# Regrouping the tail of the wide products into three parts, filler transposes on the tensor engine after it, and new positions for the modulation work inside a tile body

A Trainium2 kernel in raw Bass, reviewed for correctness before it was run.

## The reference

~~~python
import jax, jax.numpy as jnp
from jax import lax
import numpy as np
D_MODEL = 2048
BATCH = 1
SEQ = 256
DEPTH = 2
N_A_LAYERS = DEPTH // 2
N_B_LAYERS = DEPTH - N_A_LAYERS
GLA_HEADS = 4
GLA_QK_DIM = D_MODEL // 2
GLA_V_DIM = D_MODEL
GLA_DK = GLA_QK_DIM // GLA_HEADS
GLA_DV = GLA_V_DIM // GLA_HEADS
GLA_GATE_RANK = 16
GLA_GATE_TAU = 16.0
GLA_CHUNK = 64
GLA_IN_DIM = 2 * GLA_QK_DIM + 2 * GLA_V_DIM + GLA_GATE_RANK
SB_HEADS = 16
SB_HEAD_DIM = D_MODEL // SB_HEADS
SB_DIM = SB_HEADS * SB_HEAD_DIM
SB_Q_BLOCK = 128
D_FF = 4 * D_MODEL
N_MOD = 6
DEEPNORM_ALPHA = (2.0 * DEPTH) ** 0.25
DEEPNORM_BETA = (8.0 * DEPTH) ** -0.25
LN_EPS = 1e-5
RMS_EPS = 1e-5
kernel_name = "yoco_gla_stickbreaking_deepnorm_adaln"
def layer_norm(x, g, b):
    xf = x.astype(jnp.float32)
    mu = jnp.mean(xf, axis=-1, keepdims=True)
    xc = xf - mu
    var = jnp.mean(xc * xc, axis=-1, keepdims=True)
    return (xc * lax.rsqrt(var + LN_EPS) * g.astype(jnp.float32) + b.astype(jnp.float32)).astype(x.dtype)
def gla_mixer(h, w_in, w_gate_up, b_gate, norm_g, w_out):
    B, T, _ = h.shape
    n_chunks = T // GLA_CHUNK
    proj = h @ w_in
    q, k, v, r, gl = jnp.split(
        proj, [GLA_QK_DIM, 2 * GLA_QK_DIM, 2 * GLA_QK_DIM + GLA_V_DIM, 2 * GLA_QK_DIM + 2 * GLA_V_DIM], axis=-1)
    log_a = jax.nn.log_sigmoid((gl @ w_gate_up + b_gate).astype(jnp.float32)) / GLA_GATE_TAU
    def to_chunks(t, d):
        return t.astype(jnp.float32).reshape(B, n_chunks, GLA_CHUNK, GLA_HEADS, d).transpose(0, 3, 1, 2, 4)
    qc = to_chunks(q, GLA_DK) * (GLA_DK ** -0.5)
    kc = to_chunks(k, GLA_DK)
    vc = to_chunks(v, GLA_DV)
    bc = jnp.cumsum(to_chunks(log_a, GLA_DK), axis=3)
    b_last = bc[:, :, :, -1:, :]
    q_dec = qc * jnp.exp(bc)
    k_intra = kc * jnp.exp(-bc)
    k_state = kc * jnp.exp(b_last - bc)
    chunk_decay = jnp.exp(b_last[:, :, :, 0, :])
    causal = jnp.tril(jnp.ones((GLA_CHUNK, GLA_CHUNK), dtype=jnp.float32))
    scores = jnp.einsum('bhncd,bhnsd->bhncs', q_dec, k_intra) * causal
    o_intra = jnp.einsum('bhncs,bhnse->bhnce', scores, vc)
    def step(state, xs):
        qd, ks, vv, dec = xs
        o = jnp.einsum('bhcd,bhde->bhce', qd, state)
        state = state * dec[..., None] + jnp.einsum('bhcd,bhce->bhde', ks, vv)
        return state, o
    xs = (jnp.moveaxis(q_dec, 2, 0), jnp.moveaxis(k_state, 2, 0),
          jnp.moveaxis(vc, 2, 0), jnp.moveaxis(chunk_decay, 2, 0))
    s0 = jnp.zeros((B, GLA_HEADS, GLA_DK, GLA_DV), jnp.float32)
    _, o_inter = lax.scan(step, s0, xs)
    o = o_intra + jnp.moveaxis(o_inter, 0, 2)
    o = o.transpose(0, 2, 3, 1, 4).reshape(B, T, GLA_HEADS, GLA_DV)
    o = o * lax.rsqrt(jnp.mean(o * o, axis=-1, keepdims=True) + RMS_EPS) * norm_g.astype(jnp.float32)
    o = o.reshape(B, T, GLA_V_DIM) * jax.nn.silu(r.astype(jnp.float32))
    return o.astype(h.dtype) @ w_out
def shared_kv(x, cs, kv_ada_w, kv_ada_b, w_kv):
    B, T, _ = x.shape
    mod = (cs @ kv_ada_w + kv_ada_b)[:, None, :]
    shift, scale = jnp.split(mod, 2, axis=-1)
    kv = (x * (1.0 + scale) + shift) @ w_kv
    k, v = jnp.split(kv, 2, axis=-1)
    return (k.reshape(B, T, SB_HEADS, SB_HEAD_DIM), v.reshape(B, T, SB_HEADS, SB_HEAD_DIM))
def stick_breaking_attention(q, k, v):
    B, T, H, dh = q.shape
    nb = T // SB_Q_BLOCK
    qf = (q.astype(jnp.float32) * (dh ** -0.5)).reshape(B, nb, SB_Q_BLOCK, H, dh).transpose(1, 0, 3, 2, 4)
    kf = k.astype(jnp.float32).transpose(0, 2, 1, 3)
    vf = v.astype(jnp.float32).transpose(0, 2, 1, 3)
    k_pos = jnp.arange(T)
    def block(args):
        qb, start = args
        q_pos = start + jnp.arange(SB_Q_BLOCK)
        mask = k_pos[None, :] < q_pos[:, None]
        z = jnp.einsum('bhqd,bhkd->bhqk', qb, kf)
        log_beta = jax.nn.log_sigmoid(z)
        log_not = jnp.where(mask, log_beta - z, 0.0)
        later = lax.cumsum(log_not, axis=3, reverse=True) - log_not
        a = jnp.where(mask, jnp.exp(log_beta + later), 0.0)
        return jnp.einsum('bhqk,bhkd->bhqd', a, vf)
    starts = jnp.arange(nb) * SB_Q_BLOCK
    o = lax.map(block, (qf, starts))
    return o.transpose(1, 0, 3, 2, 4).reshape(B, T, H * dh).astype(q.dtype)
def sb_mixer(h, k, v, w_q, w_out):
    B, T, _ = h.shape
    q = (h @ w_q).reshape(B, T, SB_HEADS, SB_HEAD_DIM)
    return stick_breaking_attention(q, k, v) @ w_out
def sq_relu_mlp(h, w1, b1, w2, b2):
    u = jax.nn.relu(h @ w1 + b1)
    return (u * u) @ w2 + b2
def setup_inputs(seed: int = 0) -> dict:
    key = jax.random.key(seed)
    ks = jax.random.split(key, 24)
    def nrm(k, shape, std):
        return jax.random.normal(k, shape, jnp.float32) * std
    d = D_MODEL
    gla_col_scale = jnp.concatenate([
        jnp.ones((2 * GLA_QK_DIM,), jnp.float32),
        jnp.full((GLA_V_DIM,), DEEPNORM_BETA, jnp.float32),
        jnp.ones((GLA_V_DIM + GLA_GATE_RANK,), jnp.float32)])
    kv_col_scale = jnp.concatenate([
        jnp.ones((SB_DIM,), jnp.float32), jnp.full((SB_DIM,), DEEPNORM_BETA, jnp.float32)])
    return {
        "x": nrm(ks[0], (BATCH, SEQ, d), 1.0),
        "c": nrm(ks[1], (BATCH, d), 1.0),
        "ada_w": nrm(ks[2], (DEPTH, d, N_MOD * d), 0.1 * d ** -0.5),
        "ada_b": nrm(ks[3], (DEPTH, N_MOD * d), 0.01),
        "ln_g": 1.0 + nrm(ks[4], (DEPTH, 2, d), 0.02),
        "ln_b": nrm(ks[5], (DEPTH, 2, d), 0.02),
        "gla_w_in": nrm(ks[6], (N_A_LAYERS, d, GLA_IN_DIM), d ** -0.5) * gla_col_scale,
        "gla_w_gate_up": nrm(ks[7], (N_A_LAYERS, GLA_GATE_RANK, GLA_QK_DIM), GLA_GATE_RANK ** -0.5),
        "gla_b_gate": nrm(ks[8], (N_A_LAYERS, GLA_QK_DIM), 0.5),
        "gla_norm_g": 1.0 + nrm(ks[9], (N_A_LAYERS, GLA_DV), 0.02),
        "gla_w_out": nrm(ks[10], (N_A_LAYERS, GLA_V_DIM, d), DEEPNORM_BETA * GLA_V_DIM ** -0.5),
        "kv_ada_w": nrm(ks[11], (d, 2 * d), 0.1 * d ** -0.5),
        "kv_ada_b": nrm(ks[12], (2 * d,), 0.01),
        "w_kv": nrm(ks[13], (d, 2 * SB_DIM), d ** -0.5) * kv_col_scale,
        "sb_w_q": nrm(ks[14], (N_B_LAYERS, d, SB_DIM), d ** -0.5),
        "sb_w_out": nrm(ks[15], (N_B_LAYERS, SB_DIM, d), DEEPNORM_BETA * SB_DIM ** -0.5),
        "mlp_w1": nrm(ks[16], (DEPTH, d, D_FF), d ** -0.5),
        "mlp_b1": nrm(ks[17], (DEPTH, D_FF), 0.02),
        "mlp_w2": nrm(ks[18], (DEPTH, D_FF, d), DEEPNORM_BETA * D_FF ** -0.5),
        "mlp_b2": nrm(ks[19], (DEPTH, d), 0.02),
    }
def reference(x, c, ada_w, ada_b, ln_g, ln_b, gla_w_in, gla_w_gate_up, gla_b_gate, gla_norm_g,
              gla_w_out, kv_ada_w, kv_ada_b, w_kv, sb_w_q, sb_w_out, mlp_w1, mlp_b1, mlp_w2, mlp_b2):
    cs = jax.nn.silu(c)
    k_shared = None
    v_shared = None
    for l in range(DEPTH):
        mod = (cs @ ada_w[l] + ada_b[l])[:, None, :]
        sh_a, sc_a, g_a, sh_m, sc_m, g_m = jnp.split(mod, N_MOD, axis=-1)
        h = x * (1.0 + sc_a) + sh_a
        if l < N_A_LAYERS:
            y = gla_mixer(h, gla_w_in[l], gla_w_gate_up[l], gla_b_gate[l], gla_norm_g[l], gla_w_out[l])
        else:
            if k_shared is None:
                k_shared, v_shared = shared_kv(x, cs, kv_ada_w, kv_ada_b, w_kv)
            j = l - N_A_LAYERS
            y = sb_mixer(h, k_shared, v_shared, sb_w_q[j], sb_w_out[j])
        x = layer_norm(DEEPNORM_ALPHA * x + (1.0 + g_a) * y, ln_g[l, 0], ln_b[l, 0])
        h = x * (1.0 + sc_m) + sh_m
        y = sq_relu_mlp(h, mlp_w1[l], mlp_b1[l], mlp_w2[l], mlp_b2[l])
        x = layer_norm(DEEPNORM_ALPHA * x + (1.0 + g_m) * y, ln_g[l, 1], ln_b[l, 1])
    return x
_drawn_inputs = setup_inputs
def setup_inputs(seed=0):
    import zlib
    import numpy as np
    out = dict(_drawn_inputs(seed))
    spreads = {}
    factors = {'ada_b': 4.379,
     'gla_norm_g': 25.36,
     'kv_ada_w': 4.094,
     'kv_ada_b': 25.624,
     'mlp_b1': 4.353,
     'mlp_b2': 2.965}
    for name, (base, spread) in spreads.items():
        noise = np.random.default_rng([zlib.crc32(name.encode()), seed]).standard_normal(out[name].shape)
        drawn = base * np.exp(spread * noise) if base else spread * noise
        out[name] = __import__('jax').numpy.asarray(drawn.astype(out[name].dtype))
    for name, factor in factors.items():
        out[name] = (out[name] * factor).astype(out[name].dtype)
    return out
~~~

## The kernel before

This version passed the check below.

Parts that the change does not touch are left out, as marked.

~~~python
import concourse.bass as bass
import numpy as np
from concourse import mybir
from collections import defaultdict
from contextlib import ExitStack
P = 128
D = 2048
SEQ = 256
TOK = SEQ // P
KT = D // P
FF = 4 * D
RANK = 16
TAU = 16.0
CHUNK = 64
NCH = SEQ // CHUNK
GLA_H = 4
GLA_DK = D // 2 // GLA_H
GLA_DV = D // GLA_H
GJ = D // 2 // P
SB_H = 16
DH = D // SB_H
ALPHA = 4.0 ** 0.25
EPS = 1e-5
TW = 1024
SW = 512
ST = 8
BODY = 16
RING = 4
_sizes = [("lead", 24), ("gq1", 8), ("gv", 32), ("gr", 32), ("go", 32),
          ("u0", 128), ("d0", 128), ("aq", 32), ("ak", 32), ("av", 32), ("ao", 32),
          ("u1", 128), ("d1", 128)]
T0 = {}
_at = 0
for _n, _s in _sizes:
    T0[_n] = _at
    _at += _s
N_TILES = _at
MODS = ["lead", "lead", "g_a0", "sh_m0", "sc_m0", "g_m0", "sh_k", "sc_k", "sh_a1", "sc_a1",
        "g_a1", "sh_m1", "sc_m1", "g_m1"]
MOD = {n: KT * i for i, n in enumerate(MODS)}
N_MODT = KT * len(MODS)
LEAD, LEAD_BUFS = 2 * KT, 8
LEAD_MODS = 4
LEAD_TILES = 3
MOD_AT = {8: tuple(range(1, 16, 2)), 6: (1, 4, 6, 9, 12, 14), 4: (1, 5, 9, 13), 2: (6, 14), 0: ()}
SCHEDULE = [("gv", 0, 4, 8), ("go", 0, 2, 6), ("u0", 0, 8, 6), ("d0", 0, 4, 6), ("d0", 64, 1, 2), ("d0", 80, 3, 6),
            ("aq", 0, 4, 6), ("av", 0, 2, 2), ("ao", 0, 2, 4), ("u1", 0, 4, 4), ("u1", 64, 12, 0)]
HALF_BODY, HALF_BODY_MODS = 8, 4
PLAN = {T0["gq1"]: (LEAD, HALF_BODY_MODS)}
_a = LEAD + HALF_BODY_MODS
for _n, _off, _bodies, _per in SCHEDULE:
    for _b in range(_bodies):
        PLAN[T0[_n] + _off + BODY * _b] = (_a, _per)
        _a += _per
assert _a == N_MODT
U0 = {"gv": 4, "gr": 8, "u0": 12, "aq": 28, "ak": 32, "av": 36, "u1": 40}
S0 = {"u0": 4, "aq": 20, "ak": 24, "u1": 28}
N_GLA_TURNED = 4
H_GLA, H_GLAO, H_M0, H_Q, H_KV, H_M1 = range(6)
PAIRS = KT // 2
Z_AT = [T0["ak"] + 15 + 6 * p for p in range(SB_H // 2)]
HEAD_AT = [T0["av"] + 8 * (p // 2) + 12 + p % 2 for p in range(SB_H // 2)]
HEAD_SPLIT_AT = [T0["av"] + 28 + p for p in range(4)] + [T0["ao"] + i for i in (1, 2, 9, 10)]
GLAO_AT = [T0["gr"] + i for i in (24, 25, 26, 27, 31)] + [T0["go"] + i for i in (0, 7, 8)]
PRE = 2
def build_kernel(nc, tiles, mods, c_t, x_rows, mod_b, ln_t, b1_t, bg_t, w_gl, wgu, normg, ln_rows, b2_rows, out):
    F32, F32R, BF16 = mybir.dt.float32, mybir.dt.float32r, mybir.dt.bfloat16
    ACT, ALU = mybir.ActivationFunctionType, mybir.AluOpType
    ctx = ExitStack()
    with ctx:
        def sb(name, shape, dt=F32):
            return ctx.enter_context(nc.sbuf_tensor(name, shape, dt))
        def sem(name):
            return ctx.enter_context(nc.semaphore(name))
        raw = sb("raw", [P, RING, TW])
        w_hi = sb("w_hi", [P, RING, TW], F32R)
        w_lo = sb("w_lo", [P, RING, TW], F32R)
        mod_w = sb("mod_w", [P, 2, D])
        cs = sb("cs", [P, D])
        X = sb("X", [P, TOK, D])
        h_hi = sb("h_hi", [P, KT, SEQ], F32R)
        h_lo = sb("h_lo", [P, KT, SEQ], F32R)
        R = sb("R", [P, 8 * D])
        G = sb("G", [P, D])
        S = sb("S", [P, D])
        ident = sb("ident", [P, P])
        ones = sb("ones", [P, P])
        neg_ones = sb("neg_ones", [P, P])
# ... lines 89 to 99 left out
        c_col = sb("c_col", [P, 2, KT])
        stats = sb("stats", [P, TOK, 4, 6])
        mv = sb("mv", [P, TOK, 2])
        rstd = sb("rstd", [P, 8])
        ssq = sb("ssq", [P, 8])
        eps = sb("eps", [P, 1])
        ps = ctx.enter_context(nc.psum_tensor("ps", [P, 8, 512], F32))
# ... lines 107 to 109 left out
        KK = [R[:, kk_at[n]:kk_at[n + 1]].rearrange("p (j t) -> p j t", j=GJ) for n in range(NCH)]
        bc_f, tmp_f = R[:, 4 * D:5 * D], R[:, 5 * D:6 * D]
        reset_f, wgu_f = R[:, 3 * D:4 * D], R[0:RANK, 2 * D:2 * D + D // 2]
        SC = R[:, kk_at[NCH]:kk_at[NCH] + D].rearrange("p (h s t) -> p h s t", h=GLA_H, s=TOK)
        o_junk = R[:, 8 * D - GLA_DV:8 * D]
        normg_sb = R[:, kk_at[NCH] + D:kk_at[NCH] + D + GLA_DV]
        gV = R[:, 0:2 * D].rearrange("p (a d) -> p a d", a=TOK)
        gR = R[:, 2 * D:4 * D].rearrange("p (a d) -> p a d", a=TOK)
        gO = R[:, 4 * D:6 * D].rearrange("p (a d) -> p a d", a=TOK)
        glT = S[0:RANK, TW:TW + SEQ]
        xT = R[:, 0:2 * D].rearrange("p (k t) -> p k t", k=KT)
# ... lines 121 to 123 left out
        kT = R[:, 0:2 * D].rearrange("p (h t) -> p h t", h=SB_H)
        aV = R[:, 2 * D:4 * D].rearrange("p (a d) -> p a d", a=TOK)
        qT = R[:, 4 * D:6 * D].rearrange("p (h t) -> p h t", h=SB_H)
        ZW = SEQ + P
# ... lines 128 to 132 left out
        lead_bufs = [mod_w[:, 0, :], mod_w[:, 1, :], *(R[:, i * D:(i + 1) * D] for i in range(4, 8)), G[:], S[:]]
        raw_loaded = [sem(f"raw_loaded{i}") for i in range(RING)]
        mod_loaded = [sem(f"mod_loaded{i}") for i in range(2)]
        c_loaded, x_loaded, setup_loaded = sem("c_loaded"), sem("x_loaded"), sem("setup_loaded")
        ln_loaded, b2_loaded, out_stored = sem("ln_loaded"), sem("b2_loaded"), sem("out_stored")
        lead_loaded = [sem(f"lead_loaded{i}") for i in range(LEAD_BUFS)]
        consts_made, sc_cleared, normg_loaded = sem("consts_made"), sem("sc_cleared"), sem("normg_loaded")
        c_diag, c_spread, diag_made = sem("c_diag"), sem("c_spread"), sem("diag_made")
        mod_b_loaded, gl_loaded = sem("mod_b_loaded"), sem("gl_loaded")
        xt_copied, lead_coef, gl_done = sem("xt_copied"), sem("lead_coef"), sem("gl_done")
        hi_ready, lo_ready, tile_used, mod_done = sem("hi_ready"), sem("lo_ready"), sem("tile_used"), sem("mod_done")
        c_ln, c_log, c_sig, cs_ready = sem("c_ln"), sem("c_log"), sem("c_sig"), sem("cs_ready")
        coef_ready, xn_ready, x_updated = sem("coef_ready"), sem("xn_ready"), sem("x_updated")
        h_turned, h_full, h_hi_ready, h_lo_ready = (sem(n) for n in ("h_turned", "h_full", "h_hi_ready", "h_lo_ready"))
        rows_copied, blocks_turned = sem("rows_copied"), sem("blocks_turned")
        turned_act, turned_dve, squared = sem("turned_act"), sem("turned_dve"), sem("squared")
        src_hi, src_lo = sem("src_hi"), sem("src_lo")
        g_diag, g_summed, g_copied = sem("g_diag"), sem("g_summed"), sem("g_copied")
        var_ready, rstd_ready = sem("var_ready"), sem("rstd_ready")
        act_step, dve_step = sem("act_step"), sem("dve_step")
        gl_copied, gate_done, gate_sum = sem("gl_copied"), sem("gate_done"), sem("gate_sum")
        gate_ln, bc_ready, decay_ready = sem("gate_ln"), sem("bc_ready"), sem("decay_ready")
        qk_ready, scores_done, scores_copied, scores_masked = (
            sem("qk_ready"), sem("scores_done"), sem("scores_copied"), sem("scores_masked"))
        r_ln, r_log, r_sig, quarter_done = sem("r_ln"), sem("r_log"), sem("r_sig"), sem("quarter_done")
        o_done, o_copied, r_gated, o_rstd, o_ready = (
            sem("o_done"), sem("o_copied"), sem("r_gated"), sem("o_rstd"), sem("o_ready"))
        z_done, z_ln, sp_ready, later_done, logit_ready, a_exp, head_done, head_kept, head_hi, head_lo = (
            sem(n) for n in ("z_done", "z_ln", "sp_ready", "later_done", "logit_ready", "a_exp",
                             "head_done", "head_kept", "head_hi", "head_lo"))
        block = ctx.enter_context(nc.Block())
        def h_bank(occ, pr):
            return {H_GLAO: 6 + pr % 2, H_KV: 4 + pr % 2}.get(occ, 4 + pr % 4)
        HALF_AT = {2 * i: i for i in range(HALF_BODY_MODS)}
        def mod_positions(per_body):
            return {j: i for i, j in enumerate(MOD_AT[per_body])}
        @block.sync
        def _(sp):
            sp.dma_start(c_col[:, 0, :], c_t).then_inc(c_loaded, 16)
            sp.dma_start(mod_bt[:], mod_b).then_inc(mod_b_loaded, 16)
            def load_tile(t, slot, first=False):
                if not first:
                    sp.wait_ge(lo_ready, t - RING + 1)
                sp.dma_start(raw[:, slot, :], tiles[bass.ds(t, 1), :, :].rearrange("a p n -> p (a n)"))\
                  .then_inc(raw_loaded[slot], 16)
            def load_mod(a, slot, first=False):
# ... lines 179 to 195 left out
            for pr in range(PAIRS):
                for i in range(LEAD_MODS):
                    load_lead(LEAD_MODS * pr + i)
                    if pr == 0 and i == 0:
                        sp.dma_start(X[:], x_rows).then_inc(x_loaded, 16)
                        sp.dma_start(gl_w, w_gl).then_inc(gl_loaded, 16)
# ... lines 202 to 205 left out
            for name, off, bodies, per in SCHEDULE:
                t = T0[name] + off
                with sp.Fori(0, bodies) as b:
                    body(t + BODY * b, PLAN[t][0] + per * b, per)
            for tok in range(TOK):
                for half in range(2):
                    cols = slice(half * TW, (half + 1) * TW)
                    sp.wait_ge(x_updated, 3 + 2 * tok + half + 1)
                    sp.dma_start(out[tok * P:(tok + 1) * P, cols], X[:, tok, cols]).then_inc(out_stored, 16)
            sp.wait_ge(out_stored, 16 * 2 * TOK)
        @block.gpsimd
        def _(pool):
            nc.gpsimd.memset(ident[:], 0.0).then_inc(diag_made, 1)
            nc.gpsimd.memset(ones[:], 1.0).then_inc(diag_made, 1)
            pool.wait_ge(diag_made, 2)
            nc.gpsimd.affine_select(out=ident[:], in_=ident[:], compare_op=ALU.not_equal, fill=1.0, base=0,
                                    pattern=[[-1, P]], channel_multiplier=1).then_inc(diag_made, 1)
            for dst, src in ((lnt, ln_t), (b1t, b1_t), (bgt, bg_t)):
# ... lines 224 to 239 left out
            pool.wait_ge(consts_made, 10)
            nc.gpsimd.tensor_copy(ident_bf[:], ident[:]).then_inc(consts_made, 1)
            pool.wait_ge(mod_done, LEAD)
            nc.gpsimd.memset(SC, 0.0).then_inc(sc_cleared, 1)
            pool.dma_start(normg_sb, normg).then_inc(normg_loaded, 16)
            for i in range(4):
                part = gR[:, :, i * SW:(i + 1) * SW]
                pool.wait_ge(r_sig, i + 1)
                nc.gpsimd.tensor_tensor(part, part, rows_buf.rearrange("p (a n) -> p a n", a=TOK), ALU.mult).then_inc(r_gated, 1)
            def load_rows(l):
                pool.dma_start(Bg[l], ln_rows[l, 0, :, :]).then_inc(ln_loaded, 16)
# ... lines 251 to 264 left out
        CONSTS, SETUP = 11, 64
        GATE_BANK = [4, 2, 4, 2]
        HALF_END = [[T0[n] + k * (h + 1) for h in range(2)] for n, k in (("go", 16), ("d0", 64), ("ao", 16), ("d1", 64))]
        LN_LOADS = [32, 64, 96, 128]
        @block.scalar
        def _(act):
            steps = [0]
            def link(ins):
                steps[0] += 1
                ins.then_inc(act_step, 1)
                act.wait_ge(act_step, steps[0])
            def split_tile(t, slot, lap, first=False):
# ... lines 277 to 280 left out
            H = defaultdict(list)
# ... lines 282 to 301 left out
            def relu(s, i, layer):
                def f():
# ... lines 304 to 308 left out
                    for blk in range(4):
                        col = 64 * layer + 4 * i + blk
                        ins = nc.scalar.activation(turned_buf[:, blk * SEQ:(blk + 1) * SEQ], ps[:, 6 + blk // 2, (blk % 2) * SEQ:(blk % 2 + 1) * SEQ],
                                                   ACT.Relu, bias=b1t[:, bass.ds(col, 1)])
                    ins.then_inc(turned_act, 1)
                return f
            def keep_turned(s, dst, scale=1.0):
# ... lines 316 to 320 left out
            def h_full_pair(occ, pr, plain=False, co=None):
# ... lines 322 to 327 left out
                else:
                    for i in range(2):
                        kt = 2 * pr + i
                        ins = nc.scalar.activation(full[:, i * SEQ:(i + 1) * SEQ], ps[:, h_bank(occ, pr), i * SEQ:(i + 1) * SEQ],
                                                   ACT.Identity, scale=co[:, 0, kt:kt + 1], bias=co[:, 1, kt:kt + 1])
                ins.then_inc(h_full, 1)
            def h_split_pair(occ, pr, used=None):
                act.wait_ge(h_full, PAIRS * occ + pr + 1)
# ... lines 336 to 383 left out
            for pr in range(PAIRS):
                act.wait_ge(lead_coef, pr + 1)
                for kt in (2 * pr, 2 * pr + 1):
                    ins = nc.scalar.activation(xT[:, kt, :], xT[:, kt, :], ACT.Identity, scale=coef[:, 0, kt:kt + 1], bias=coef[:, 1, kt:kt + 1])
                ins.then_inc(h_full, 1)
                act.wait_ge(h_full, pr + 1)
                nc.scalar.activation(h_hi[:, 2 * pr:2 * pr + 2, :], xT[:, 2 * pr:2 * pr + 2, :], ACT.Copy).then_inc(h_hi_ready, 1)
# ... lines 391 to 422 left out
            K, V, RR, O = T0["gq1"], T0["gv"], T0["gr"], T0["go"]
# ... lines 424 to 454 left out
            def r_out(i):
                def f():
                    v_out(i, gR, RR)()
                    if i:
                        act.wait_ge(r_sig, i)
                        act.wait_ge(o_ready, i)
                    else:
# ... lines 462 to 465 left out
            def r_gate(i):
                def f():
                    act.wait_ge(r_log, i + 1)
                    nc.scalar.activation(rows_buf, rows_buf, ACT.Exp).then_inc(r_sig, 1)
                return f
            for h in range(GLA_H):
                B = RR + 8 * h
# ... lines 473 to 516 left out
            Q, K, V, O = T0["aq"], T0["ak"], T0["av"], T0["ao"]
# ... lines 518 to 568 left out
        def _(dve):
            steps = [0]
            def link(ins):
                steps[0] += 1
                ins.then_inc(dve_step, 1)
                dve.wait_ge(dve_step, steps[0])
            def split_tile(t, slot, first=False):
# ... lines 576 to 584 left out
            H = defaultdict(list)
# ... lines 586 to 601 left out
            def make_coef(co, scale, shift, ln):
                sc, sh = MOD[scale], MOD[shift]
                dve.wait_ge(mod_done, max(sc, sh) + KT)
                link(nc.vector.tensor_tensor(co[:, 2, :], mod_t[:, sc:sc + KT], mod_bt[:, sc:sc + KT], ALU.add))
                link(nc.vector.tensor_tensor(co[:, 1, :], mod_t[:, sh:sh + KT], mod_bt[:, sh:sh + KT], ALU.add))
                g, b = lnt[:, 2 * ln * KT:(2 * ln + 1) * KT], lnt[:, (2 * ln + 1) * KT:(2 * ln + 2) * KT]
                link(nc.vector.scalar_tensor_tensor(co[:, 3, :], co[:, 2, :], 1.0, b, ALU.add, ALU.mult))
                link(nc.vector.tensor_tensor(co[:, 1, :], co[:, 1, :], co[:, 3, :], ALU.add))
                nc.vector.scalar_tensor_tensor(co[:, 0, :], co[:, 2, :], 1.0, g, ALU.add, ALU.mult).then_inc(coef_ready, 1)
            def h_pair(occ, pr):
                dve.wait_ge(h_hi_ready, PAIRS * occ + pr + 1)
                full = turned_buf[:, (pr % 2) * 512:(pr % 2 + 1) * 512]
                nc.vector.tensor_tensor(h_lo[:, 2 * pr:2 * pr + 2, :], full.rearrange("p (a t) -> p a t", a=2),
                                        h_hi[:, 2 * pr:2 * pr + 2, :].bitcast(F32), ALU.subtract).then_inc(h_lo_ready, 1)
            def h_start(occ, t):
                for pr in range(2, PAIRS):
                    H[t + pr].append(lambda pr=pr: h_pair(occ, pr))
            def gate_diag(occ, name):
                g = MOD[name]
                dve.wait_ge(mod_done, g + KT)
                link(nc.vector.scalar_tensor_tensor(coef[:, 2, :], mod_t[:, g:g + KT], 1.0, mod_bt[:, g:g + KT], ALU.add, ALU.add))
                nc.vector.tensor_tensor(G[:].rearrange("p (j n) -> p j n", n=P), ident[:].unsqueeze(1).to_broadcast([P, KT, P]),
                                        coef[:, 2, :].unsqueeze(2).to_broadcast([P, KT, P]), ALU.mult).then_inc(g_diag, 1)
            def residual(occ, half, tok, alpha, ns=(0, 1)):
                bank = {(0, 0): 0, (0, 1): 4, (1, 0): 2, (1, 1): 6}[half, tok] + ns[0]
                at, width = half * TW + ns[0] * SW, len(ns) * SW
                cols = slice(at, at + width)
                stage = S[:, tok * TW + ns[0] * SW:tok * TW + ns[0] * SW + width]
                if half == 1 and 2 * tok + ns[0] < 3:
                    dve.wait_ge(quarter_done, 3 * occ + 2 * tok + ns[0] + 1)
                else:
                    dve.wait_ge(tile_used, HALF_END[occ][half])
                dve.wait_ge(g_copied, 2 * occ + 2)
                link(nc.vector.tensor_tensor(stage, ps[:, bank:bank + len(ns), :].rearrange("p a n -> p (a n)"), G[:, cols], ALU.mult))
                link(nc.vector.scalar_tensor_tensor(X[:, tok, cols], X[:, tok, cols], alpha, stage, ALU.mult, ALU.add))
                for i in ns:
                    ins = nc.vector.bn_stats(stats[:, tok, 2 * half + i, :], X[:, tok, half * TW + i * SW:half * TW + (i + 1) * SW])
                return ins
            def variance(tok):
                nc.vector.bn_aggr(mv[:, tok, :], stats[:, tok, :, :].rearrange("p a b -> p (a b)")).then_inc(var_ready, 1)
            def norm_columns(occ, q):
                for tok in range(TOK):
                    dve.wait_ge(var_ready, 2 * occ + tok + 1)
                    dve.wait_ge(rstd_ready, 2 * occ + tok + 1)
                    x = X[:, tok, q * SW:(q + 1) * SW]
                    ins = nc.vector.tensor_scalar(x, x, mv[:, tok, 0:1], rstd[:, tok:tok + 1], ALU.subtract, ALU.mult)
                ins.then_inc(xn_ready, 1)
            def last_quarters(occ, alpha):
                for tok in range(TOK):
                    for n in range(2):
                        link(residual(occ, 1, tok, alpha, (n,)))
                    variance(tok)
            def normalise(occ, alpha, t, h):
                last_quarters(occ, alpha)
                norm_columns(occ, 0)
                split_tile(t, 0)
                split_tile(t + 1, 1)
                norm_columns(occ, 1)
                h_pair(h, 0)
                h_pair(h, 1)
                norm_columns(occ, 2)
                norm_columns(occ, 3)
            def half0(occ, alpha):
                return {8: [lambda: link(residual(occ, 0, 0, alpha))], 12: [lambda: link(residual(occ, 0, 1, alpha))]}
            def update_piece(l, q, mult):
                tok, cols = q // 2, slice((q % 2) * TW, (q % 2 + 1) * TW)
                def f():
                    if q == 0 and mult:
                        dve.wait_ge(ln_loaded, LN_LOADS[l])
                        dve.wait_ge(h_turned, PAIRS * {0: H_M0, 1: H_KV, 2: H_M1}[l] + PAIRS)
                        dve.wait_ge(xn_ready, 4 * (l + 1))
                    row = (Bg if mult else Bb)[l][:, cols]
                    ins = nc.vector.tensor_tensor(X[:, tok, cols], X[:, tok, cols], row, ALU.mult if mult else ALU.add)
                    if q == 3 and not mult:
                        ins.then_inc(x_updated, 1)
                    else:
                        link(ins)
                return f
            def update_hooks(l, t):
                pieces = [update_piece(l, q, m) for q in range(4) for m in (True, False)]
                for j, f in enumerate(pieces):
                    H[t + j].append(f)
            def merge(a, b):
# ... lines 685 to 687 left out
            dve.wait_ge(c_sig, 1)
            link(nc.vector.tensor_tensor(c_col[:, 0, :], c_col[:, 0, :], c_col[:, 1, :], ALU.mult))
            dve.wait_ge(diag_made, 3)
            nc.vector.tensor_tensor(S[:].rearrange("p (j n) -> p j n", n=P), ident[:].unsqueeze(1).to_broadcast([P, KT, P]),
                                    c_col[:, 0, :].unsqueeze(2).to_broadcast([P, KT, P]), ALU.mult).then_inc(c_diag, 1)
            dve.wait_ge(cs_ready, 1)
# ... lines 694 to 702 left out
            for pr in range(PAIRS + 1):
                for i in range(LEAD_MODS):
                    if pr < PAIRS:
                        lead_mod(LEAD_MODS * pr + i)
                    if pr and i == 0:
                        lead_h(pr - 1)
                    if pr and i < LEAD_TILES:
                        lead_tile(LEAD_TILES * (pr - 1) + i)
                if pr < PAIRS:
# ... lines 712 to 722 left out
            def log_sigmoid():
                dve.wait_ge(gate_sum, 1)
                dve.wait_ge(gate_ln, 1)
                link(nc.vector.scalar_tensor_tensor(tmp_f, bc_f, 0.0, tmp_f, ALU.min, ALU.subtract))
            def running_sums():
                nc.vector.tensor_tensor_scan(bc_f, reset_f, tmp_f, 0.0, ALU.mult, ALU.add).then_inc(bc_ready, 1)
# ... lines 729 to 732 left out
            def gla_keys(i):
                def f():
# ... lines 735 to 738 left out
                    for n in range(NCH):
                        c = slice(n * CHUNK, (n + 1) * CHUNK)
                        ins = nc.vector.tensor_tensor(KK[n][:, js, c], turned[:, :, c], gEki[:, js, c], ALU.mult)
                        if n + 1 < NCH:
                            ins = nc.vector.tensor_tensor(KK[n + 1][:, js, c], turned[:, :, c], gEks[:, js, c], ALU.mult)
                    ins.then_inc(turned_dve, 1)
                return f
            def gla_decayed():
                dve.wait_ge(turned_dve, 2)
                for n in (2, 3):
                    w = CHUNK * (n - 1)
                    link(nc.vector.tensor_tensor(KK[n][:, :, 0:w], KK[n - 1][:, :, 0:w],
                                                 decay[:, :, n - 1:n].to_broadcast([P, GJ, w]), ALU.mult))
            def gla_queries(i):
# ... lines 753 to 760 left out
            def scores_masked_out():
                dve.wait_ge(scores_copied, 1)
                for st in range(TOK):
# ... lines 764 to 767 left out
                    ins = nc.vector.tensor_tensor(SC[:, :, st, st * P + CHUNK:(st + 1) * P], ps[:, 4:8, hi],
                                                  incl[:, CHUNK:P].unsqueeze(1).to_broadcast([P, GLA_H, CHUNK]), ALU.mult)
                ins.then_inc(scores_masked, 1)
            K, V, RR, O = T0["gq1"], T0["gv"], T0["gr"], T0["go"]
            for at, f in ((3, gate_logits), (7, log_sigmoid), (8, running_sums), (10, sums_to_end), (15, gla_keys(0)),
# ... lines 773 to 785 left out
            def r_logit(i):
                def f():
                    dve.wait_ge(r_ln, i + 1)
                    nc.vector.scalar_tensor_tensor(rows_buf.rearrange("p (a n) -> p a n", a=TOK), gR[:, :, i * SW:(i + 1) * SW], 0.0,
                                                   rows_buf.rearrange("p (a n) -> p a n", a=TOK), ALU.min, ALU.subtract).then_inc(r_log, 1)
                return f
            def o_gate(i):
                def f():
                    dve.wait_ge(r_gated, i + 1)
                    part, o = gR[:, :, i * SW:(i + 1) * SW], gO[:, :, i * SW:(i + 1) * SW]
                    nc.vector.tensor_tensor(o, o, part, ALU.mult).then_inc(o_ready, 1)
                return f
            for h in range(GLA_H):
                B = RR + 8 * h
# ... lines 800 to 811 left out
            def mlp(layer):
# ... lines 813 to 836 left out
                def bias_rows():
                    dve.wait_ge(g_copied, 4 + 4 * layer)
                    dve.wait_ge(b2_loaded, 16 * (layer + 1))
                    dve.wait_ge(x_updated, l + 1)
                    link(nc.vector.tensor_tensor(S[:], S[:], G[:], ALU.mult))
                def add_bias(tok):
                    return lambda: link(nc.vector.scalar_tensor_tensor(X[:, tok, :], X[:, tok, :], ALPHA, S[:], ALU.mult, ALU.add))
                for half in range(2):
                    t = down + 64 * half
# ... lines 846 to 858 left out
            Q, K, V, O = T0["aq"], T0["ak"], T0["av"], T0["ao"]
# ... lines 860 to 877 left out
                    dve.wait_ge(later_done, p + 1)
                    nc.vector.tensor_tensor(w1, w1, ps[:, 4:6, 0:ZW], ALU.add).then_inc(logit_ready, 1)
                return f
            def o_split(p):
                def f():
                    dve.wait_ge(head_hi, p + 1)
                    nc.vector.tensor_tensor(h_lo[:, 2 * p:2 * p + 2, :], qT[:, 2 * p:2 * p + 2, :],
                                            h_hi[:, 2 * p:2 * p + 2, :].bitcast(F32), ALU.subtract).then_inc(head_lo, 1)
                return f
            for p in range(SB_H // 2):
                H[Z_AT[p] + 4].append(z_part(p))
                H[Z_AT[p] + 6].append(a_part(p))
                H[HEAD_SPLIT_AT[p] + 1].append(o_split(p))
            for j, f in half0(2, ALPHA).items():
                H[O + 16 + j] += f
            run(Q, skip=PRE)
            for i in range(1, 8):
                run(Q + BODY * i)
            make_coef(coef, "sc_m1", "sh_m1", 2)
            normalise(2, ALPHA, T0["u1"], H_M1)
            mlp(1)
            last_quarters(3, 1.0)
            dve.wait_ge(ln_loaded, LN_LOADS[3])
            for tok in range(TOK):
                dve.wait_ge(var_ready, 6 + tok + 1)
                for half in range(2):
                    cols = slice(half * TW, (half + 1) * TW)
                    x = X[:, tok, cols]
                    link(nc.vector.scalar_tensor_tensor(x, x, mv[:, tok, 0:1], Bg[3][:, cols], ALU.subtract, ALU.mult))
                    dve.wait_ge(rstd_ready, 6 + tok + 1)
                    nc.vector.scalar_tensor_tensor(x, x, rstd[:, tok:tok + 1], Bb[3][:, cols], ALU.mult, ALU.add).then_inc(x_updated, 1)
        @block.tensor
        def _(pe):
            mm = nc.tensor.matmul
            def product(dst, hs, ws, start, stop, more=False):
                hh, hl = hs
                wh, wl = ws
                mm(dst, hh, wh, start=start, stop=False, skip_group_check=more)
                mm(dst, hh, wl, start=False, stop=False, skip_group_check=more)
                return mm(dst, hl, wh, start=False, stop=stop, skip_group_check=more)
            def h_part(kt, tok):
                c = slice(tok * P, (tok + 1) * P)
                return h_hi[:, kt, c], h_lo[:, kt, c]
            def w_part(slot, c):
                return w_hi[:, slot, c], w_lo[:, slot, c]
            def stripe_tile(t, j, par, inputs=None, slot=None, bank=None):
# ... lines 924 to 928 left out
                for i in range(2):
                    kt = 2 * (j % ST) + i
                    for tok in range(TOK):
                        last = product(ps[:, bank + tok, :], h_part(kt, tok), w_part(slot, slice(i * SW, (i + 1) * SW)),
                                       kt == 0, kt == KT - 1)
                last.then_inc(tile_used, 1)
            H = defaultdict(list)
# ... lines 936 to 942 left out
            def turn(u, s, freed, rows=rows_buf):
                def f():
# ... lines 945 to 947 left out
                    for blk in range(4):
                        for tok in range(TOK):
                            o = (blk % 2) * SEQ + tok * P
                            last = nc.tensor.transpose(ps[:, 6 + blk // 2, o:o + P],
                                                       rows[:, tok * SW + blk * P:tok * SW + (blk + 1) * P], ident[:])
                    last.then_inc(blocks_turned, 1)
                return f
            def turn_pair(occ, pr, src, bufs=4):
                if occ == H_GLA and pr >= bufs:
                    pe.wait_ge(xt_copied, pr - bufs + 1)
                elif pr >= bufs:
                    pe.wait_ge(h_full, PAIRS * occ + pr - bufs + 1)
                for i in range(2):
                    kt = 2 * pr + i
                    for tok in range(TOK):
                        last = nc.tensor.transpose(ps[:, h_bank(occ, pr), i * SEQ + tok * P:i * SEQ + (tok + 1) * P],
                                                   src[:, tok, kt * P:(kt + 1) * P], ident[:])
                last.then_inc(h_turned, 1)
            def turn_normed(occ, pr, l):
# ... lines 967 to 980 left out
                        last = mm(ps[:, GATE_BANK[occ] + n, :], ones[:], G[:, r * TW + n * 512:r * TW + (n + 1) * 512], start=True, stop=True)
                    last.then_inc(g_summed, 1)
                return f
            HALF_BANKS = {0: (0, 4), 1: (2, 6)}
            def wide(t, half, first, src, hooks=None, last=False):
                def ready(j):
                    pe.wait_ge(lo_ready, t + j + 1)
                    if src(j) is not None:
                        pe.wait_ge(*src(j))
                def tile(j, toks, ns=(0, 1)):
                    for tok in toks:
                        for n in ns:
                            ins = product(ps[:, HALF_BANKS[half][tok] + n, :], h_part(j, tok), w_part(j % RING, slice(n * SW, (n + 1) * SW)),
                                          first and j == 0, first and j == BODY - 1, more=not first)
                    return ins
                for j in range(BODY - RING if last else BODY):
                    ready(j)
                    tile(j, range(TOK)).then_inc(tile_used, 1)
                    for f in (H.get(t + j, ()) if hooks is None else hooks.get(j, ())):
                        f()
                if last:
                    for q in range(4):
                        for j in range(BODY - RING, BODY):
                            if q == 0:
                                ready(j)
                            ins = tile(j, [q // 2], [q % 2])
                            if q == 3:
                                ins.then_inc(tile_used, 1)
                        if q < 3:
                            ins.then_inc(quarter_done, 1)
            pe.wait_ge(c_diag, 1)
            for n in range(4):
                last = mm(ps[:, n, :], ones[:], S[:, n * SW:(n + 1) * SW], start=True, stop=True)
            last.then_inc(c_spread, 1)
            pe.wait_ge(x_loaded, 16)
            pe.wait_ge(consts_made, CONSTS)
            for pr in range(PAIRS):
                turn_pair(H_GLA, pr, X)
            pe.wait_ge(xt_copied, PAIRS)
            pe.wait_ge(gl_loaded, 16)
            for pr in range(PAIRS):
                pe.wait_ge(h_lo_ready, pr + 1)
                for kt in (2 * pr, 2 * pr + 1):
                    c = slice(kt * RANK, (kt + 1) * RANK)
                    last = mm(ps[0:RANK, 6, 0:SEQ], gl_w[:, c], xT[:, kt, :], start=kt == 0, stop=kt == KT - 1)
                if pr == PAIRS - 1:
                    last.then_inc(gl_done, 1)
                for i, bank in enumerate((2, 0, 4)):
                    t = LEAD_TILES * pr + i
                    stripe_tile(t, pr, None, slot=t % RING, bank=bank)
            def gates():
# ... lines 1032 to 1048 left out
            def o_head(h):
                def f():
# ... lines 1051 to 1054 left out
                    else:
                        pe.wait_ge(o_copied, h)
                        pe.wait_ge(g_copied, min(h, 2))
                    for tok in range(TOK):
                        for st in range(tok + 1):
                            last = mm(ps[:, 4 + tok, :], SC[:, h, st, tok * P:(tok + 1) * P],
# ... lines 1061 to 1073 left out
            K, V, RR, O = T0["gq1"], T0["gv"], T0["gr"], T0["go"]
            H[K + 0].append(gates)
            for i, copied in enumerate((1, 0, 2, 3)):
                H[K + 4 * i + 11].append(turn(copied, i, [(gate_sum, 1)] if i == 0 else [(turned_dve, i)], gla_rows[i]))
            H[V + 20].append(scores)
# ... lines 1079 to 1097 left out
            def mlp(layer):
# ... lines 1099 to 1101 left out
                def freed(s):
                    return [] if isinstance(s, int) and s == N_GLA_TURNED else [(turned_act, s - N_GLA_TURNED)]
                def hooks(b, first=False):
                    i = 2 * b
                    late = {11: [turn(u + i, s + i, freed(s + i))]}
                    return {**late, **{j: [f] for j, f in enumerate(rest)}} if first else {**late, 3: [turn(u + i - 1, s + i - 1, freed(s + i - 1))]}
                stripes(up, u, occ, hooks(0, first=True))
                with pe.Fori(1, 8) as b:
# ... lines 1110 to 1127 left out
            Q, K, V, O = T0["aq"], T0["ak"], T0["av"], T0["ao"]
# ... lines 1129 to 1236 left out
def kernel(**inputs):
# ... lines 1238 to 1241 left out
    for name, a in _layout(**{k: np.asarray(v) for k, v in inputs.items()}).items():
        a = np.ascontiguousarray(a)
        arrays[f"in_{name}"] = a
        args.append(nc.dram_tensor(f"in_{name}", a.shape, mybir.dt.from_np(a.dtype), kind="ExternalInput").ap())
    args.append(nc.dram_tensor("out", (SEQ, D), mybir.dt.float32, kind="ExternalOutput").ap())
# ... lines 1247 to 1250 left out
~~~

## The change

The last four tiles of each wide product were finished in four quarters. They are now finished in three parts listed in `LAST_PARTS`: both column blocks of token block 0, then the two column blocks of token block 1 one at a time, so that the vector engine runs fewer and wider residual steps. After the last part the tensor engine issues `WARM` transposes of the identity into an idle PSUM bank, so that its clock stays up while the vector engine normalises. The modulation rows are also taken earlier in the bodies that take six or four of them, so that less vector work is left near the end of such a body.

~~~diff
--- before.py
+++ after.py
@@ -41,9 +41,9 @@
 N_MODT = KT * len(MODS)
 LEAD, LEAD_BUFS = 2 * KT, 8
 LEAD_MODS = 4
 LEAD_TILES = 3
-MOD_AT = {8: tuple(range(1, 16, 2)), 6: (1, 4, 6, 9, 12, 14), 4: (1, 5, 9, 13), 2: (6, 14), 0: ()}
+MOD_AT = {8: tuple(range(1, 16, 2)), 6: (0, 2, 5, 7, 10, 12), 4: (1, 4, 8, 11), 2: (6, 14), 0: ()}
 SCHEDULE = [("gv", 0, 4, 8), ("go", 0, 2, 6), ("u0", 0, 8, 6), ("d0", 0, 4, 6), ("d0", 64, 1, 2), ("d0", 80, 3, 6),
             ("aq", 0, 4, 6), ("av", 0, 2, 2), ("ao", 0, 2, 4), ("u1", 0, 4, 4), ("u1", 64, 12, 0)]
 HALF_BODY, HALF_BODY_MODS = 8, 4
 PLAN = {T0["gq1"]: (LEAD, HALF_BODY_MODS)}
@@ -61,8 +61,10 @@
 Z_AT = [T0["ak"] + 15 + 6 * p for p in range(SB_H // 2)]
 HEAD_AT = [T0["av"] + 8 * (p // 2) + 12 + p % 2 for p in range(SB_H // 2)]
 HEAD_SPLIT_AT = [T0["av"] + 28 + p for p in range(4)] + [T0["ao"] + i for i in (1, 2, 9, 10)]
 GLAO_AT = [T0["gr"] + i for i in (24, 25, 26, 27, 31)] + [T0["go"] + i for i in (0, 7, 8)]
+LAST_PARTS = [(0, (0, 1)), (1, (0,)), (1, (1,))]
+WARM = 14
 PRE = 2
 def build_kernel(nc, tiles, mods, c_t, x_rows, mod_b, ln_t, b1_t, bg_t, w_gl, wgu, normg, ln_rows, b2_rows, out):
     F32, F32R, BF16 = mybir.dt.float32, mybir.dt.float32r, mybir.dt.bfloat16
     ACT, ALU = mybir.ActivationFunctionType, mybir.AluOpType
@@ -153,9 +155,9 @@
         gl_copied, gate_done, gate_sum = sem("gl_copied"), sem("gate_done"), sem("gate_sum")
         gate_ln, bc_ready, decay_ready = sem("gate_ln"), sem("bc_ready"), sem("decay_ready")
         qk_ready, scores_done, scores_copied, scores_masked = (
             sem("qk_ready"), sem("scores_done"), sem("scores_copied"), sem("scores_masked"))
-        r_ln, r_log, r_sig, quarter_done = sem("r_ln"), sem("r_log"), sem("r_sig"), sem("quarter_done")
+        r_ln, r_log, r_sig, part_done = sem("r_ln"), sem("r_log"), sem("r_sig"), sem("part_done")
         o_done, o_copied, r_gated, o_rstd, o_ready = (
             sem("o_done"), sem("o_copied"), sem("r_gated"), sem("o_rstd"), sem("o_ready"))
         z_done, z_ln, sp_ready, later_done, logit_ready, a_exp, head_done, head_kept, head_hi, head_lo = (
             sem(n) for n in ("z_done", "z_ln", "sp_ready", "later_done", "logit_ready", "a_exp",
@@ -626,10 +628,10 @@
                 bank = {(0, 0): 0, (0, 1): 4, (1, 0): 2, (1, 1): 6}[half, tok] + ns[0]
                 at, width = half * TW + ns[0] * SW, len(ns) * SW
                 cols = slice(at, at + width)
                 stage = S[:, tok * TW + ns[0] * SW:tok * TW + ns[0] * SW + width]
-                if half == 1 and 2 * tok + ns[0] < 3:
-                    dve.wait_ge(quarter_done, 3 * occ + 2 * tok + ns[0] + 1)
+                if half == 1 and (tok, ns) != LAST_PARTS[-1]:
+                    dve.wait_ge(part_done, 2 * occ + LAST_PARTS.index((tok, ns)) + 1)
                 else:
                     dve.wait_ge(tile_used, HALF_END[occ][half])
                 dve.wait_ge(g_copied, 2 * occ + 2)
                 link(nc.vector.tensor_tensor(stage, ps[:, bank:bank + len(ns), :].rearrange("p a n -> p (a n)"), G[:, cols], ALU.mult))
@@ -645,15 +647,15 @@
                     dve.wait_ge(rstd_ready, 2 * occ + tok + 1)
                     x = X[:, tok, q * SW:(q + 1) * SW]
                     ins = nc.vector.tensor_scalar(x, x, mv[:, tok, 0:1], rstd[:, tok:tok + 1], ALU.subtract, ALU.mult)
                 ins.then_inc(xn_ready, 1)
-            def last_quarters(occ, alpha):
-                for tok in range(TOK):
-                    for n in range(2):
-                        link(residual(occ, 1, tok, alpha, (n,)))
-                    variance(tok)
+            def last_parts(occ, alpha):
+                for tok, ns in LAST_PARTS:
+                    link(residual(occ, 1, tok, alpha, ns))
+                    if ns[-1] == 1:
+                        variance(tok)
             def normalise(occ, alpha, t, h):
-                last_quarters(occ, alpha)
+                last_parts(occ, alpha)
                 norm_columns(occ, 0)
                 split_tile(t, 0)
                 split_tile(t + 1, 1)
                 norm_columns(occ, 1)
@@ -895,9 +897,9 @@
                 run(Q + BODY * i)
             make_coef(coef, "sc_m1", "sh_m1", 2)
             normalise(2, ALPHA, T0["u1"], H_M1)
             mlp(1)
-            last_quarters(3, 1.0)
+            last_parts(3, 1.0)
             dve.wait_ge(ln_loaded, LN_LOADS[3])
             for tok in range(TOK):
                 dve.wait_ge(var_ready, 6 + tok + 1)
                 for half in range(2):
@@ -998,17 +1000,19 @@
                     tile(j, range(TOK)).then_inc(tile_used, 1)
                     for f in (H.get(t + j, ()) if hooks is None else hooks.get(j, ())):
                         f()
                 if last:
-                    for q in range(4):
+                    for part, (tok, ns) in enumerate(LAST_PARTS):
                         for j in range(BODY - RING, BODY):
-                            if q == 0:
+                            if part == 0:
                                 ready(j)
-                            ins = tile(j, [q // 2], [q % 2])
-                            if q == 3:
+                            ins = tile(j, [tok], ns)
+                            if part == len(LAST_PARTS) - 1:
                                 ins.then_inc(tile_used, 1)
-                        if q < 3:
-                            ins.then_inc(quarter_done, 1)
+                        if part < len(LAST_PARTS) - 1:
+                            ins.then_inc(part_done, 1)
+                    for i in range(WARM):
+                        nc.tensor.transpose(ps[:, 5, (i % 4) * P:(i % 4 + 1) * P], ident[:], ident[:])
             pe.wait_ge(c_diag, 1)
             for n in range(4):
                 last = mm(ps[:, n, :], ones[:], S[:, n * SW:(n + 1) * SW], start=True, stop=True)
             last.then_inc(c_spread, 1)
~~~

## The check

The check is the build for the chip, then a run in the instruction-level simulator with its race detector on. The run must end, and the outputs must be finite and agree with the reference within bounds. The ways it can end:

A. it passes
B. a data race: two accesses to the same memory (SBUF, PSUM or DRAM) that nothing orders, a PSUM bank conflict among them
C. a semaphore race: a wait that different increments can meet, or an increment or clear that is not ordered with a wait and can change what the wait sees
D. deadlock or hang: instructions wait on each other for ever, whether the build finds the cycle, the simulator stops, or the run times out
E. NaN or inf turns up in an output or on the way
F. wrong values: finite, but they differ from the reference by more than the check allows
G. a read of memory that was never written or still holds another tile's data, or an access out of bounds
H. the build refuses the kernel: no space, an operand or instruction that the hardware rules do not allow, or a check of the builder such as low-precision accumulation
I. the chip stops the program with an error

## The review, before the run

**Filler transposes into bank 5 (least trusted).** The new writes are `nc.tensor.transpose(ps[:, 5, ...], ident[:], ident[:])`.
- Bank 5 holds token block 1 of half 0 (`HALF_BANKS = {0: (0, 4), 1: (2, 6)}`). Its reader is `residual(occ, 0, 1)`, which takes `ps[:, 4:6, :]` on the vector engine.
- For `ao` that reader hangs at `H[O + 16 + 12]`, inside the same body that ends with the fillers. It is wrapped in `link(...)`, so the vector engine has finished it before splitting tiles 13 to 15.
- In part 0 the tensor engine runs `ready(j)` up to j = 15, which is `lo_ready >= t + 16`. The read is therefore ordered before the fillers.
- In `d0` the separate low-load body at offset 64 suggests that the read falls three bodies earlier. The `go` and `mlp` hook lines are not shown.
- While the fillers run, the vector engine reads banks 2, 3, 6 and 7. The skill page on PSUM forbids two engines in one bank and quadrant at once. No shared bank appears here.
- The next users of bank 5 are the `turn_normed` transposes, issued later in the same tensor queue, and their readers wait on `h_turned`.
- The fillers overwrite each other on one engine in program order. `product` already writes one destination three times in a row without a wait.
- The fillers clear bank 5's written bits. Its half 0 sums have been consumed, so nothing accumulates onto them.
- `ident` was made before `consts_made`, which the tensor engine waited on. `ps` and `ident` are both fp32, as in `turn`.

**`part_done` counts.** The tensor engine adds 2 per occurrence. Waits are `2 * occ + index + 1`, that is 2·occ+1 for (0,(0,1)) and 2·occ+2 for (1,(0,)). The third part waits on `tile_used` at `HALF_END[occ][1]`, and the last part still increments that once for each of its four tiles. Final value is 8, with one incrementing engine. Half 0 calls with `ns=(0, 1)` take the `else` branch, as before.

**Weight slots.** Tiles 12 to 15 fill all four slots and are released only in the last part, as before. Each bank still gets `start` at j = 0 and `stop` at j = 15 when `first` is set. The order of sums within a bank is unchanged, so the numerics are identical.

**Residual of width 1024.** Part 0 reads banks 2 and 3 together and stages in `S[:, 0:1024]`. The half 0 call at hook 8 already writes those same bytes in that shape. Two `bn_stats` run and only the second is linked, which half 0 also did before the same `bn_aggr`.

**Variance.** `ns[-1] == 1` is true for parts 0 and 2, so `var_ready` rises by 2 per occurrence, with token 0 first. That matches the waits `2 * occ + tok + 1`.

**`MOD_AT`.** The counts stay at 6 and 4, so `PLAN` and the `N_MODT` assertion hold. Up to the end of `ao`, 32+4+32+12+48+24+2+18+24+4+8 = 208 rows are done, exactly what `make_coef(coef, "sc_m1", ...)` needs. Every position moves earlier or stays, so no vector-engine wait on `mod_done` can precede its own increment where it did not before. Even counts keep buffer parity.

**Load order and deadlock.** With two buffers, the load of row a needs row a−2 finished.
- At position 0 of a six-row body that follows another six-row body, that is the previous body's position 10, and at position 2 its position 12.
- After the two-row body (6, 14), position 2 needs position 14. By then the ring has already required the previous body's tile 15 to be split.
- No cycle arises, including across `normalise`, which splits the next two tiles early.

**Position 0 with `run(Q, skip=PRE)`.** The body of `run` is not shown. If it skipped rows below index 2, the old position 1 would have been lost too. `HALF_AT` already uses key 0.

**Names.** Both shown uses of `quarter_done` and both calls of `last_quarters` are replaced.

A 0.89, B 0.04, C 0.01, D 0.03, E 0.003, F 0.01, G 0.004, H 0.01, I 0.003

Forecast: A

## The result

The version passed the check.

## Why

**Fillers in bank 5.** The new writes are `nc.tensor.transpose(ps[:, 5, ...], ident[:], ident[:])`. Bank 5 belongs to half 0 of token block 1 (`HALF_BANKS = {0: (0, 4), 1: (2, 6)}`), and its last reader there is `residual(occ, 0, 1, alpha)`.

For `ao` that read is hooked at `O + 16 + 12`, inside the body that ends with the fillers. It is linked, so the vector engine waits for it to finish. The tensor engine, in part 0, calls `ready(j)` up to j = 15, which is `pe.wait_ge(lo_ready, t + j + 1)`. The fillers follow in the tensor engine's own order.

Gate sums also pass through `GATE_BANK[occ] + n`, with base 4 for two occurrences. `dve.wait_ge(g_copied, 2 * occ + 2)` in `residual` puts their copy ahead of the same chain.

While the fillers run, the vector engine may still read banks 2, 3, 6 and 7. Bank 6 for the fillers could have collided with the residual of token block 1, since nothing orders that read before them; the Trainium skill's page "PSUM — Partial Sum Buffer" forbids two engines in one bank and quadrant at once.

The fillers can clear written bits only in bank 5, whose sums are consumed by then. Later transposes into that bank come after them in the tensor queue.

**Parts against reads.** Part 0 finishes banks 2 and 3 before its increment, and the vector engine reads both in one instruction. Part 1 finishes bank 6 before its increment, and part 2 then writes only bank 7. An increment after bank 2 alone would have let the read of bank 3 race with matmuls.

**Counts of `part_done`.** Each occurrence adds 2 and waits for 2·occ+1 and 2·occ+2. A multiplier left at 3 would fail at occ = 1: the second wait would ask for 5 when only 4 can have come, and occurrence 2 depends on occurrence 1, so the program would stop there.

**Variance.** `ns[-1] == 1` fires after (0,(0,1)) and (1,(1,)), so each `bn_aggr` follows all four `bn_stats` of its token block. A test of `ns[0] == 0` would have aggregated token block 1 before its last group was taken.

**Sums.** Each bank still takes tiles 12 to 15 in order, and within each the same three products. Only the interleaving between banks changed. The weight slots are still released once per tile, in the last part.

**Modulation rows.** The new tuples keep 6 and 4 entries, so `PLAN` stays right. The total before `make_coef(coef, "sc_m1", "sh_m1", 2)` is 208, and the wait asks for 192 + 16 = 208. A tuple one entry short would leave that wait unmet.

**Not settled.** The loading body of the sync engine, `run`, and the hooks of `go` and of both `mlp` calls are left out above. For these the pass shows that the orders hold, but not by which line. No run with a part removed is shown, so none of the slips above has been tried (not run).

## On a chip

The pass says nothing about speed: the Trainium skill's page "TensorE: Matmul & The Clock Gate" states that transpose-mode work does not count as busy in the same way for the clock gate, so whether `WARM = 14` transposes keep the tensor engine's clock up is open. That rests on the skill page; no chip run is shown.

## The review in hindsight

The forecast was right. The deciding step was to follow bank 5 from its last reader, through `link`, the splits of tiles 13 to 15 and `lo_ready >= t + 16`, to the fillers. The second was to count `part_done` at two per occurrence against its waits.

Two weak points remain, an omission and a miscount. The review treated the residual as the only reader to order before the fillers and did not mention the gate sums written through `GATE_BANK`. The line `dve.wait_ge(g_copied, 2 * occ + 2)` closes that path.

It also wrote that "the ring has already required the previous body's tile 15 to be split" before the row load at position 2. If that load sits beside the load of the body's tile 2, which is tile 18 counted from the previous body, `sp.wait_ge(lo_ready, t - RING + 1)` gives 18 − 4 + 1 = 15, so only tiles 0 to 14 are required. The conclusion survives: to reach the row at position 14 the vector engine needs only tiles and rows loaded before, so the sync engine's wait closes no cycle. The loading body is left out above, so the exact placing could not be read.

## What to carry to other kernels

When filler work writes a PSUM bank, list every engine that used that bank earlier and find the wait that puts each use before the filler, then check which banks other engines read or write while it runs. When a semaphore's increments per round change, recompute the multiplier in every wait and test it on the second round, since round zero hides a wrong one. When steps are merged, check that each wide read waits for all the banks it covers and that each aggregate still follows all of its parts.
